# A change to a kernel

A Trainium2 kernel in Tile for eight cores. Each change is traced through the code before it is run; then its result is given, and at the end why.

## The reference

~~~python
import jax, jax.numpy as jnp
from jax import lax
import numpy as np
D_MODEL = 1024
BATCH = 1
SEQ = 512
DEPTH = 1
CHUNK = 64
CONV_W = D_MODEL
CONV_A_K = 3
LRU_W = D_MODEL
LRU_HEADS = 8
LRU_BW = LRU_W // LRU_HEADS
CONV_B_K = 4
LRU_C = 8.0
D_FF = 4 * D_MODEL
N_MOD = 6
N_IN = 3 * CONV_W + 2 * LRU_W + 2 * D_MODEL
EPS = 1e-6
SPLITS = (CONV_W, 2 * CONV_W, 3 * CONV_W, 3 * CONV_W + LRU_W,
          3 * CONV_W + 2 * LRU_W, 3 * CONV_W + 2 * LRU_W + D_MODEL)
kernel_name = "hybrid_shortconv_rglru_sandwich_adaln"
def rms_norm(x, g):
    xf = x.astype(jnp.float32)
    y = xf * lax.rsqrt(jnp.mean(xf * xf, axis=-1, keepdims=True) + EPS)
    return (y * g.astype(jnp.float32)).astype(x.dtype)
def causal_dwconv(x, w, b):
    k_w = w.shape[0]
    s = x.shape[1]
    xp = jnp.pad(x, ((0, 0), (k_w - 1, 0), (0, 0)))
    y = b
    for k in range(k_w):
        y = y + xp[:, k:k + s, :] * w[k]
    return y
def block_diag_linear(x, w, b):
    bsz, s, _ = x.shape
    xh = x.reshape(bsz, s, LRU_HEADS, LRU_BW)
    y = jnp.einsum("bshi,hij->bshj", xh, w).reshape(bsz, s, LRU_W)
    return y + b
def _lin_combine(left, right):
    a1, b1 = left
    a2, b2 = right
    return a1 * a2, a2 * b1 + b2
def chunked_linear_scan(a, b):
    bsz, s, w = a.shape
    n = s // CHUNK
    a_c = a.reshape(bsz, n, CHUNK, w)
    b_c = b.reshape(bsz, n, CHUNK, w)
    a_cum, h_loc = lax.associative_scan(_lin_combine, (a_c, b_c), axis=2)
    def step(h_prev, inp):
        a_k, h_k = inp
        h_full = h_k + a_k * h_prev[:, None, :]
        return h_full[:, -1, :], h_full
    h0 = jnp.zeros((bsz, w), a.dtype)
    _, hs = lax.scan(step, h0, (jnp.swapaxes(a_cum, 0, 1), jnp.swapaxes(h_loc, 0, 1)))
    return jnp.swapaxes(hs, 0, 1).reshape(bsz, s, w)
def rg_lru(x, w_r, b_r, w_i, b_i, lam):
    xf = x.astype(jnp.float32)
    r = jax.nn.sigmoid(block_diag_linear(xf, w_r.astype(jnp.float32), b_r.astype(jnp.float32)))
    i = jax.nn.sigmoid(block_diag_linear(xf, w_i.astype(jnp.float32), b_i.astype(jnp.float32)))
    log_a = -LRU_C * r * jax.nn.softplus(-lam.astype(jnp.float32))
    a = jnp.exp(log_a)
    mult = jnp.sqrt(-jnp.expm1(2.0 * log_a))
    h = chunked_linear_scan(a, mult * (i * xf))
    return h.astype(x.dtype)
def hybrid_mixer(h, w_in, conv_a_w, conv_a_b, w_a_out, conv_b_w, conv_b_b,
                 w_gate_r, b_gate_r, w_gate_i, b_gate_i, lru_lambda, w_b_out, w_o):
    proj = h @ w_in
    b_a, c_a, v_a, x_b, g_b, u_a, u_b = jnp.split(proj, SPLITS, axis=-1)
    y_a = b_a * causal_dwconv(c_a * v_a, conv_a_w, conv_a_b)
    x_b = causal_dwconv(x_b, conv_b_w, conv_b_b)
    y_b = rg_lru(x_b, w_gate_r, b_gate_r, w_gate_i, b_gate_i, lru_lambda) * jax.nn.gelu(g_b)
    m = jax.nn.sigmoid(u_a) * (y_a @ w_a_out) + jax.nn.sigmoid(u_b) * (y_b @ w_b_out)
    return m @ w_o
def sq_relu_mlp(h, w_up, w_down):
    return jnp.square(jax.nn.relu(h @ w_up)) @ w_down
def setup_float32(seed: int = 0) -> dict:
    key = jax.random.key(0)
    ks = jax.random.split(key, 24)
    L, D = DEPTH, D_MODEL
    f32 = jnp.float32
    def nrm(k, shape, scale):
        return jax.random.normal(k, shape, f32) * scale
    u = jax.random.uniform(ks[15], (L, LRU_W), f32, 0.9, 0.999)
    return {
        "x": nrm(ks[0], (BATCH, SEQ, D), 1.0),
        "c": nrm(ks[1], (BATCH, D), 1.0),
        "w_mod": nrm(ks[2], (L, D, N_MOD * D), 0.5 * D ** -0.5),
        "b_mod": nrm(ks[3], (L, N_MOD * D), 0.02),
        "g_pre_mix": 1.0 + nrm(ks[4], (L, D), 0.02),
        "g_post_mix": 1.0 + nrm(ks[5], (L, D), 0.02),
        "w_in": nrm(ks[6], (L, D, N_IN), D ** -0.5),
        "conv_a_w": nrm(ks[7], (L, CONV_A_K, CONV_W), CONV_A_K ** -0.5),
        "conv_a_b": nrm(ks[8], (L, CONV_W), 0.02),
        "w_a_out": nrm(ks[9], (L, CONV_W, D), CONV_W ** -0.5),
        "conv_b_w": nrm(ks[10], (L, CONV_B_K, LRU_W), CONV_B_K ** -0.5),
        "conv_b_b": nrm(ks[11], (L, LRU_W), 0.02),
        "w_gate_r": nrm(ks[12], (L, LRU_HEADS, LRU_BW, LRU_BW), LRU_BW ** -0.5),
        "b_gate_r": nrm(ks[13], (L, LRU_W), 0.02),
        "w_gate_i": nrm(ks[14], (L, LRU_HEADS, LRU_BW, LRU_BW), LRU_BW ** -0.5),
        "b_gate_i": nrm(ks[16], (L, LRU_W), 0.02),
        "lru_lambda": jnp.log(u) - jnp.log1p(-u),
        "w_b_out": nrm(ks[17], (L, LRU_W, D), LRU_W ** -0.5),
        "w_o": nrm(ks[18], (L, D, D), D ** -0.5),
        "g_pre_mlp": 1.0 + nrm(ks[19], (L, D), 0.02),
        "g_post_mlp": 1.0 + nrm(ks[20], (L, D), 0.02),
        "w_mlp_up": nrm(ks[21], (L, D, D_FF), D ** -0.5),
        "w_mlp_down": nrm(ks[22], (L, D_FF, D), D_FF ** -0.5),
    }
def reference_float32(x, c, w_mod, b_mod, g_pre_mix, g_post_mix, w_in, conv_a_w, conv_a_b,
              w_a_out, conv_b_w, conv_b_b, w_gate_r, b_gate_r, w_gate_i, b_gate_i,
              lru_lambda, w_b_out, w_o, g_pre_mlp, g_post_mlp, w_mlp_up, w_mlp_down):
    c_act = jax.nn.silu(c)
    for l in range(DEPTH):
        mod = (c_act @ w_mod[l] + b_mod[l])[:, None, :]
        sh_m, sc_m, gt_m, sh_f, sc_f, gt_f = jnp.split(mod, N_MOD, axis=-1)
        h = rms_norm(x, g_pre_mix[l]) * (1.0 + sc_m) + sh_m
        y = hybrid_mixer(h, w_in[l], conv_a_w[l], conv_a_b[l], w_a_out[l],
                         conv_b_w[l], conv_b_b[l], w_gate_r[l], b_gate_r[l],
                         w_gate_i[l], b_gate_i[l], lru_lambda[l], w_b_out[l], w_o[l])
        x = x + gt_m * rms_norm(y, g_post_mix[l])
        h = rms_norm(x, g_pre_mlp[l]) * (1.0 + sc_f) + sh_f
        y = sq_relu_mlp(h, w_mlp_up[l], w_mlp_down[l])
        x = x + gt_f * rms_norm(y, g_post_mlp[l])
    return x
_drawn_inputs = setup_float32
def setup_float32(seed=0):
    import zlib
    import numpy as np
    out = dict(_drawn_inputs(seed))
    spreads = {}
    factors = {'g_pre_mix': 5.911,
     'g_post_mix': 8.0,
     'conv_a_b': 64.0,
     'conv_b_b': 64.0,
     'b_gate_r': 200.0,
     'b_gate_i': 200.0,
     'g_pre_mlp': 28.139,
     'g_post_mlp': 104.964}
    for name, (base, spread) in spreads.items():
        noise = np.random.default_rng([zlib.crc32(name.encode()), seed]).standard_normal(out[name].shape)
        drawn = base * np.exp(spread * noise) if base else spread * noise
        out[name] = __import__('jax').numpy.asarray(drawn.astype(out[name].dtype))
    for name, factor in factors.items():
        out[name] = (out[name] * factor).astype(out[name].dtype)
    return out
def setup_inputs():
    return {k: jnp.asarray(v).astype(jnp.bfloat16) for k, v in setup_float32(0).items()}
def reference(**inputs):
    out = reference_float32(**{k: v.astype(jnp.float32) for k, v in inputs.items()})
    return jax.tree.map(lambda v: v.astype(jnp.bfloat16), out)
~~~

## The kernel

This version passes the check below.

~~~python
from concourse import mybir
import concourse.bass as bass
from concourse.libnrt import PhysicalAddress, get_dma_mask_from_physical, logical_to_physical_core_id
from concourse.masks import make_identity
AX = ("core_a", "core_b", "hbm")
ACT = mybir.ActivationFunctionType
ALU = mybir.AluOpType
GROUPS = [list(range(8))]
def input_shard_spec():
    last2 = (None, AX)
    return {
        "c": (None, AX),
        "w_mod": (None, AX, None),
        "conv_a_w": (None, None, AX),
        "conv_a_b": last2,
        "conv_b_w": (None, None, AX),
        "conv_b_b": last2,
        "w_gate_r": (None, AX, None, None),
        "b_gate_r": last2,
        "w_gate_i": (None, AX, None, None),
        "b_gate_i": last2,
        "lru_lambda": last2,
        "w_a_out": (None, None, AX),
        "w_b_out": (None, None, AX),
        "w_mlp_up": (None, None, AX),
        "w_mlp_down": (None, AX, None),
    }
def kernel(tc, ins, outs):
    nc = tc.nc
    bf = mybir.dt.bfloat16
    f32 = mybir.dt.float32
    P = 128
    D = 1024
    S = 512
    K = 8
    T = 64
    EPS = 1e-6
    with tc.sbuf_pool(name="sb", bufs=1) as sb, tc.psum_pool(name="ps", bufs=8) as ps:
        def st(shape, dt, name, tag=None):
            return sb.tile(shape, dt, name=name, tag=tag or name)
        def bank(name, shape=None, dt=f32):
            return ps.tile(shape or [P, S], dt, name=name, tag="bank")
        held = {
            "modA": ("ya0", "ya1", "yb0", "yb1", "modB", "m0", "m1", "modC", "h20", "h21"),
            "m1": ("modD", "dn00", "dn01", "dn10"),
            "h21": ("dn11", "out0", "out1"),
        }
        def exchange(name, dst, src, sems=1, behind=None, **kw):
            with tc.collective(replica_groups=GROUPS, shared_outs=[dst], sems=sems, stream=name) as cc:
                r = cc.sems[0]
                inc = cc.remote_dma_broadcast_einops(dst, src, remote_sem=r, **kw)
                trigger = [one for one in nc.cur_bb.bb.instructions if "Trigger" in type(one).__name__][-1]
                cc.wait_inc(r, inc, acquire=[dst])
            if behind is not None:
                tc.add_manual_dep(trigger, behind.name,
                                  mybir.DependencyInfo(mybir.DependencyClass.NoSync, mybir.DependencyReason.SCHED_ONLY),
                                  reason="the later chunk's partial sums first")
            for other in held.pop(name, ()):
                tc.hold_ready_signals(GROUPS, trigger, stream=other)
            return trigger
        def gather(name, dst, src):
            with tc.collective(replica_groups=GROUPS, shared_outs=[dst], sems=1, stream=name) as cc:
                r = cc.sems[0]
                for arm in tc.SwitchCoreId([mybir.EngineType.Pool]):
                    rank = arm.logical % 8
                    base = arm.logical - rank
                    cores = [logical_to_physical_core_id(base + q, arm.node_id_4) for q in range(8)]
                    masks = [get_dma_mask_from_physical(q, cores[0]) for q in cores]
                    root = PhysicalAddress.from_phys(cores[0], node_id=arm.node_id_4)
                    cc.remote_dma(dst[:, rank, :], src, remote_sem=r, pid=root.pnc, routing_id=root.rid, dma_engine_mask=masks[rank])
                    if rank == 0:
                        cc.wait_inc(r, sum(bin(m).count("1") for m in masks), acquire=[dst])
        def after(load, producer):
            tc.add_manual_dep(load.ins, producer.ins.name,
                              mybir.DependencyInfo(mybir.DependencyClass.Sync, mybir.DependencyReason.DATA),
                              reason="load paced behind an exchange")
        with tc.manual_schedule(engines={mybir.EngineType.PE}):
            def order(later, earlier, reason):
                tc.add_manual_dep(later.ins, earlier.ins.name,
                                  mybir.DependencyInfo(mybir.DependencyClass.NoSync, mybir.DependencyReason.SCHED_ONLY),
                                  reason=reason)
            table = {"load": None, "since": []}
            def act_tables(name):
                load = nc.scalar.preload_act_table_set(name)
                for one in table["since"]:
                    order(load, one, "table set still in use")
                table["load"], table["since"] = load, []
            def act(*args, **kw):
                one = nc.scalar.activation(*args, **kw)
                order(one, table["load"], "table set")
                table["since"].append(one)
                return one
            last_load = [None]
            def load(out, in_, gate=None):
                one = nc.sync.dma_start(out=out, in_=in_)
                if last_load[0] is not None:
                    order(one, last_load[0], "load order")
                last_load[0] = one
                if gate is not None:
                    after(one, gate)
                return one
            LNEXP, GELUTANH = "natural_log_exp_and_others", "gelu_apprx_tanh_and_others"
            xt = st([P, 4, D], bf, "xt", "gath")
            def load_x(i):
                load(xt[:, i, :], ins["x"][0][i * P:(i + 1) * P, :])
            act_tables(LNEXP)
            load_x(0)
            cT = st([P, 1], bf, "cT")
            with tc.high_priority():
                nc.gpsimd.dma_start(out=cT[:], in_=ins["c"][0].rearrange("(p j) -> p j", j=1))
            wma = st([P, 2048], bf, "wma")
            load(wma[:], ins["w_mod"][0][:, 0:2048])
            for i in range(1, 4):
                load_x(i)
            pid = nc.sync.partition_id()
            ident = st([P, P], bf, "ident")
            with tc.high_priority():
                make_identity(nc, ident[:])
            w_in = ins["w_in"][0].rearrange("(k p) (s c) -> p k s c", p=P, s=7)
            seg_w = {}
            def load_seg(s, gate=None):
                w = st([P, K, P], bf, f"win{s}")
                seg_w[s] = w
                return load(w[:], w_in[:, :, s, bass.ds(pid * P, P)], gate)
            BA, CA, VA, XB, GB, UA, UB = range(7)
            load_seg(XB)
            class Rows:
                def __init__(self, name, items, gate=None):
                    self.tile = st([P, P], bf, name)
                    self.pos = {}
                    self.name = name
                    pos = 0
                    nc.vector.memset(self.tile[:], 0.0)
                    for item, n, eng in items:
                        src = ins[item][0]
                        src = src if len(src.shape) == 2 else src.rearrange("(t q) -> t q", q=P)
                        row = (load if eng is nc.sync else eng.dma_start)(self.tile[pos:pos + n, :], src)
                        if gate is not None:
                            after(row, gate)
                        self.pos[item] = pos
                        pos += n
                def columns(self):
                    pv = bank(self.name + "_ps", [P, P], bf)
                    nc.tensor.transpose(pv[:], self.tile[:], ident[:])
                    self.cols = st([P, P], f32, self.name + "_cols")
                    self.copied = nc.vector.tensor_copy(self.cols[:], pv[:])
                def __call__(self, item, i=0, n=1):
                    o = self.pos[item] + i
                    return self.cols[:, o:o + n]
            ra = Rows("ra", [("b_mod", 48, nc.scalar), ("g_pre_mix", 8, nc.scalar)])
            ones = st([P, P], bf, "ones")
            nc.vector.memset(ones[:], 1.0)
            epst = st([P, 1], f32, "epst")
            nc.vector.memset(epst[:], EPS)
            tiny = st([P, 1], f32, "tiny")
            nc.vector.memset(tiny[:], 1e-18)
            xb = st([P, S + 3], bf, "xb")
            nc.vector.memset(xb[:, 0:3], 0.0)
            cva = st([P, S + 2], bf, "cva")
            nc.vector.memset(cva[:, 0:2], 0.0)
            filler = st([P, S], bf, "filler")
            nc.vector.memset(filler[:], 0.5)
            o_last = st([P, 8, 256], bf, "o_last")
            Z = 257
            spread = [st([P, 4 * Z], bf, f"spread{i}") for i in range(3)]
            def spots(tile, lo, hi):
                return tile[:].rearrange("p (q z) -> p q z", z=Z)[:, lo:hi, 0:256].rearrange("p q (a t w) -> p q a t w", a=2, w=4)[:, :, :, :, 0]
            ce = st([P, 1], f32, "ce")
            act(ce[:], cT[:], ACT.Exp, scale=-1.0)
            cd = st([P, 1], f32, "cd")
            nc.vector.tensor_scalar_add(cd[:], ce[:], 1.0)
            nc.vector.reciprocal(cd[:], cd[:])
            cact = st([P, 1], bf, "cact")
            nc.vector.tensor_mul(cact[:], cd[:], cT[:])
            mod = st([P, 48], f32, "mod")
            def mod_part(w, n, name):
                pm = bank(name + "_ps", [P, n])
                for t in range(n):
                    nc.tensor.matmul(pm[:, t:t + 1], w[:, t * P:(t + 1) * P], cact[:], start=True, stop=True)
                mine = st([P, n], f32, name + "_mine")
                sent = nc.vector.tensor_copy(mine[:], pm[:])
                got = st([P, 8, n], f32, name + "_got")
                exchange(name, got[:], mine[:], sems=16 if name == "modA" else 1, repeat="R p f -> S p R f")
                return got, sent
            def mod_sum(got, lo, n):
                first = nc.vector.tensor_reduce(mod[:, lo:lo + n], got[:].rearrange("p r f -> p f r"), axis=mybir.AxisListType.X, op=ALU.add)
                nc.vector.tensor_add(mod[:, lo:lo + n], mod[:, lo:lo + n], ra("b_mod", lo, n))
                return first
            scratch = bank("scratch")
            def warm(n):
                for _ in range(n):
                    nc.tensor.matmul(scratch[:], filler[:, 0:P], filler[:], start=True, stop=True)
            xn = st([P, 4, D], bf, "xn")
            ssx = st([P, 4, 2], f32, "ssx")
            rsx = st([P, 4], f32, "rsx")
            junk = st([P, D], bf, "junk")
            junk2 = st([P, D], bf, "junk2")
            pxT = [bank(f"pxT{j}", [P, 2, S], bf) for j in range(4)]
            done = {}
            def x_tile(i):
                F = 512
                ttr = nc.vector.tensor_tensor_reduce(out=junk2[:, F:], in0=xt[:, i, F:], in1=xt[:, i, F:], scale=1.0 / D, scalar=EPS, op0=ALU.mult,
                                               op1=ALU.add, accum_out=ssx[:, i, 1:2])
                if i == 1:
                    order(ttr, modA_sent, "modulation first")
                    order(ttr, ra.copied, "modulation first")
                sq = act(junk[:, 0:F], xt[:, i, 0:F], ACT.Square, accum_out=ssx[:, i, 0:1])
                if i >= 2:
                    order(sq, done[i - 1][0], "one tile after another")
                if i == 2:
                    order(sq, done[i - 1][1], "one tile after another")
                if i == 3:
                    order(ttr, done[1][2], "one tile after another")
                ln = act(rsx[:, i:i + 1], ssx[:, i, 0:1], ACT.Ln, bias=ssx[:, i, 1:2], scale=1.0 / D)
                ex = act(rsx[:, i:i + 1], rsx[:, i:i + 1], ACT.Exp, scale=-0.5)
                norm = nc.vector.tensor_scalar(xn[:, i, :], xt[:, i, :], rsx[:, i:i + 1], None, op0=ALU.mult)
                done[i] = (ln, ex, norm)
                for k in range(K):
                    nc.tensor.transpose(pxT[k // 2][:, k % 2, i * P:(i + 1) * P], xn[:, i, k * P:(k + 1) * P], ident[:])
                return norm
            ra.columns()
            rb = Rows("rb", [("conv_b_w", 4, nc.sync), ("conv_b_b", 1, nc.sync), ("lru_lambda", 1, nc.sync),
                             ("b_gate_r", 1, nc.sync), ("b_gate_i", 1, nc.sync)])
            with tc.high_priority():
                gotA, modA_sent = mod_part(wma, 16, "modA")
            wgr = st([P, P], bf, "wgr")
            wgi = st([P, P], bf, "wgi")
            load_seg(GB, modA_sent)
            load(wgr[:], ins["w_gate_r"][0, 0])
            load(wgi[:], ins["w_gate_i"][0, 0])
            va_load = load_seg(CA)
            for s in (VA, BA, UA, UB):
                load_seg(s)
            xs = st([T, D], bf, "xs")
            C = T // 2
            for h in range(2):
                load(xs[h * C:(h + 1) * C, :], ins["x"][0][bass.ds(pid * C + h * 256, C), :])
            wao = st([P, K, P], bf, "wao")
            load(wao[:], ins["w_a_out"][0].rearrange("(p k) c -> p k c", k=K))
            wbo = st([P, K, P], bf, "wbo")
            load(wbo[:], ins["w_b_out"][0].rearrange("(p k) c -> p k c", k=K))
            wo = st([P, K, D], bf, "wo")
            wup = st([P, K, 512], bf, "wup")
            wo_src = ins["w_o"][0].rearrange("(k p) c -> p k c", p=P)
            def load_wo(i, gate=None):
                load(wo[:, 2 * i:2 * i + 2], wo_src[:, 2 * i:2 * i + 2], gate)
            wmod_part = {}
            def load_mod(name, lo, n, gate=None):
                w = st([P, n * P], bf, name)
                load(w[:], ins["w_mod"][0][:, lo * P:(lo + n) * P], gate)
                wmod_part[name] = w
            load_mod("wmB", 16, 8)
            load_wo(0)
            x_tile(0)
            rc = Rows("rc", [("conv_a_w", 3, nc.gpsimd), ("conv_a_b", 1, nc.gpsimd), ("g_post_mix", 8, nc.gpsimd),
                             ("g_pre_mlp", 8, nc.gpsimd), ("g_post_mlp", 8, nc.gpsimd)], modA_sent)
            warm(5)
            for one in spread:
                nc.gpsimd.memset(one[:], 0.0)
            x_tile(1)
            vx = x_tile(2)
            after(va_load, vx)
            with tc.high_priority():
                mod_sum(gotA, 0, 16)
                g1 = st([P, K], f32, "g1")
                g1_done = nc.vector.scalar_tensor_tensor(g1[:], mod[:, 8:16], 1.0, ra("g_pre_mix", 0, 8), op0=ALU.add, op1=ALU.mult)
            hT = st([P, K, S], bf, "hT")
            def make_h():
                for k in range(K):
                    src = pxT[k // 2][:, k % 2, :]
                    if k in (2, 3, 6):
                        act(hT[:, k, :], src, ACT.Identity, bias=mod[:, k:k + 1], scale=g1[:, k:k + 1])
                    else:
                        nc.vector.tensor_scalar(hT[:, k, :], src, g1[:, k:k + 1], mod[:, k:k + 1], op0=ALU.mult, op1=ALU.add)
            x_tile(3)
            rb.columns()
            order(rb.copied, g1_done, "input first")
            make_h()
            KS = (0, 2, 1, 3, 4, 5, 6, 7)
            def proj(s, p=None, ks=KS):
                p = p or bank(f"proj{s}")
                for k in ks:
                    nc.tensor.matmul(p[:], seg_w[s][:, k, :], hT[:, k, :], start=k == KS[0], stop=k == KS[-1])
                return p
            pxb = proj(XB)
            nc.vector.tensor_copy(xb[:, 3:], pxb[:])
            diag_b = st([P, 4, P], bf, "diag_b")
            for t in range(4):
                dg = (nc.vector if t % 2 else nc.gpsimd).tensor_scalar_mul(diag_b[:, t, :], ident[:], rb("conv_b_w", t))
            lab = st([P, 1], f32, "lab")
            act(lab[:], rb("lru_lambda"), ACT.Abs)
            act(lab[:], lab[:], ACT.Exp, scale=-1.0)
            act(lab[:], lab[:], ACT.Ln, bias=1.0)
            lmx = st([P, 1], f32, "lmx")
            nc.gpsimd.tensor_scalar(lmx[:], rb("lru_lambda"), -1.0, 0.0, op0=ALU.mult, op1=ALU.max)
            csn = st([P, 1], f32, "csn")
            nc.gpsimd.tensor_add(csn[:], lab[:], lmx[:])
            nc.gpsimd.tensor_scalar_mul(csn[:], csn[:], -2.0)
            bgh = st([P, 2], f32, "bgh")
            nc.gpsimd.tensor_scalar_mul(bgh[:], rb("b_gate_r", 0, 2), 0.5)
            nc.gpsimd.memset(o_last[:], 0.0)
            act_tables(GELUTANH)
            pgb = proj(GB, ks=KS[0:3])
            pcb = bank("pcb")
            for t in range(4):
                nc.tensor.matmul(pcb[:], diag_b[:, t, :], xb[:, t:t + S], start=t == 0, stop=t == 3)
            xc = st([P, S], bf, "xc")
            act(xc[:], pcb[:], ACT.Identity, bias=rb("conv_b_b"))
            proj(GB, pgb, KS[3:8])
            pgr = bank("pgr")
            nc.tensor.matmul(pgr[:], wgr[:], xc[:], start=True, stop=True)
            pgi = bank("pgi")
            nc.tensor.matmul(pgi[:], wgi[:], xc[:], start=True, stop=True)
            tr = st([P, S], f32, "tr")
            act(tr[:], pgr[:], ACT.Tanh, bias=bgh[:, 0:1], scale=0.5)
            tn = st([P, S], f32, "tn")
            act(tn[:], tr[:], ACT.Tanh, bias=csn[:], scale=csn[:])
            ti = st([P, S], bf, "ti")
            act(ti[:], pgi[:], ACT.Tanh, bias=bgh[:, 1:2], scale=0.5)
            gg = st([P, S], bf, "gg")
            act(gg[:], pgb[:], ACT.Gelu_apprx_tanh)
            act_tables(LNEXP)
            u = st([P, S], f32, "u")
            nc.vector.tensor_scalar(u[:], tn[:], -1.0, 1.0, op0=ALU.mult, op1=ALU.add)
            ix = st([P, S], f32, "ix")
            nc.vector.scalar_tensor_tensor(ix[:], ti[:], 1.0, xc[:], op0=ALU.add, op1=ALU.mult)
            a = st([P, S], f32, "a")
            nc.vector.reciprocal(u[:], u[:])
            nc.vector.tensor_scalar(a[:], u[:], 2.0, -1.0, op0=ALU.mult, op1=ALU.add)
            ixu = st([P, S], bf, "ixu")
            ixu_done = nc.vector.tensor_mul(ixu[:], ix[:], u[:])
            H = S // 2
            HALF = [slice(h * H, (h + 1) * H) for h in range(2)]
            lm = st([P, S], f32, "lm")
            mul = st([P, S], bf, "mul")
            for c in HALF:
                act(lm[:, c], tn[:, c], ACT.Ln, scale=-1.0, bias=tiny[:])
                act(mul[:, c], lm[:, c], ACT.Exp, scale=0.5)
            act_tables(GELUTANH)
            bb = st([P, S], bf, "bb")
            hs = st([P, S], f32, "hs")
            yb = st([P, S], bf, "yb")
            def branch_b(h):
                c = HALF[h]
                nc.vector.tensor_mul(bb[:, c], mul[:, c], ixu[:, c])
                nc.vector.tensor_tensor_scan(hs[:, c], a[:, c], bb[:, c], 0.0 if h == 0 else hs[:, H - 1:H], op0=ALU.mult, op1=ALU.add)
                done = nc.vector.tensor_mul(yb[:, c], hs[:, c], gg[:, c])
                t = st([P, K, H], bf, f"yb_all{h}")
                exchange(f"yb{h}", t[:], yb[:, c], repeat="R (q k) f -> S (R q) k f", sizes={"k": K})
                return t, done
            pca = proj(CA)
            ca = st([P, S], bf, "ca")
            order(nc.vector.tensor_copy(ca[:], pca[:]), ixu_done, "scan first")
            rc.columns()
            diag = st([P, 3, P], bf, "diag")
            for t in range(3):
                nc.gpsimd.tensor_scalar_mul(diag[:, t, :], ident[:], rc("conv_a_w", t))
            pva = proj(VA)
            yb_all = [None, None]
            yb_all[0], yb0_done = branch_b(0)
            order(nc.vector.tensor_mul(cva[:, 2:], pva[:], ca[:]), yb0_done, "scan first")
            yb_all[1], yb1_done = branch_b(1)
            pba = proj(BA)
            ba = st([P, S], bf, "ba")
            act(ba[:], pba[:], ACT.Copy)
            pcv = bank("pcv")
            for t in range(3):
                nc.tensor.matmul(pcv[:], diag[:, t, :], cva[:, t:t + S], start=t == 0, stop=t == 2)
            ya = st([P, S], bf, "ya")
            ya_all = []
            for h in range(2):
                ya_done = nc.vector.scalar_tensor_tensor(ya[:, HALF[h]], pcv[:, HALF[h]], rc("conv_a_b"), ba[:, HALF[h]], op0=ALU.add, op1=ALU.mult)
                if h == 1:
                    order(ya_done, yb0_done, "halves in turn")
                t = st([P, K, H], bf, f"ya_all{h}")
                exchange(f"ya{h}", t[:], ya[:, HALF[h]], repeat="R (q k) f -> S (R q) k f", sizes={"k": K})
                ya_all.append(t)
            def proj_half(s, h):
                p = bank(f"proj{s}{h}", [P, H])
                for k in range(K):
                    nc.tensor.matmul(p[:], seg_w[s][:, k, :], hT[:, k, HALF[h]], start=k == 0, stop=k == K - 1)
                return p
            def mix_b(h, su):
                pb = bank(f"pb{h}", [P, H])
                for k in range(K):
                    nc.tensor.matmul(pb[:], wbo[:, k, :], yb_all[h][:, k, :], start=k == 0, stop=k == K - 1)
                mb = st([P, H], bf, f"mb{h}")
                nc.vector.tensor_mul(mb[:], pb[:], su[:])
                return mb
            def mix_a_mm(h, pa, ks):
                for k in ks:
                    nc.tensor.matmul(pa[:], wao[:, k, :], ya_all[h][:, k, :], start=k == 0, stop=k == K - 1)
            def mix_a(h, pa, su, mb):
                ma = st([P, H], bf, f"ma{h}")
                nc.vector.tensor_mul(ma[:], pa[:], su[:])
                mm = st([P, 8, C], bf, f"mm{h}")
                done = nc.vector.tensor_add(mm[:].rearrange("p s t -> p (s t)"), ma[:], mb[:])
                t = st([P, 8, C], bf, f"m_in{h}")
                exchange(f"m{h}", t[:], mm[:], rearrange="R p S t -> S p R t")
                return t, done
            def over_k(a):
                return a.unsqueeze(1).to_broadcast([P, K, C])
            def over_t(a):
                return a.unsqueeze(2).to_broadcast([P, K, C])
            m_in = [None, None]
            load_wo(1)
            load_wo(2)
            def gate(s, h):
                pu = proj_half(s, h)
                tu = st([P, H], bf, f"tu{s}{h}")
                act(tu[:], pu[:], ACT.Tanh, scale=0.5)
                su = st([P, H], bf, f"su{s}{h}")
                nc.vector.tensor_scalar(su[:], tu[:], 0.5, 0.5, op0=ALU.mult, op1=ALU.add)
                return su
            sua0 = gate(UA, 0)
            sub0 = gate(UB, 0)
            pxo = bank("pxo", [P, K, T], bf)
            for k in range(K):
                nc.tensor.transpose(pxo[:, k, :], xs[:, k * P:(k + 1) * P], ident[0:T, 0:T])
            xT = st([P, 2, K, C], bf, "xT")
            nc.vector.tensor_copy(xT[:].rearrange("p h k t -> p k h t"), pxo[:].rearrange("p k (h t) -> p k h t", h=2))
            gotB, modB_sent = mod_part(wmod_part["wmB"], 8, "modB")
            sua1 = gate(UA, 1)
            mb0 = mix_b(0, sub0)
            load_wo(3, modB_sent)
            pa0 = bank("pa0", [P, H])
            mix_a_mm(0, pa0, range(K))
            m_in[0], m0_done = mix_a(0, pa0, sua0, mb0)
            load_mod("wmC", 24, 16, m0_done)
            def load_up(i, gate=None):
                load(wup[:, 2 * i:2 * i + 2], ins["w_mlp_up"][0].rearrange("(k p) c -> p k c", p=P)[:, 2 * i:2 * i + 2], gate)
            load_up(0)
            load_up(1)
            sub1 = gate(UB, 1)
            act_tables(LNEXP)
            mb1 = mix_b(1, sub1)
            order(mod_sum(gotB, 16, 8), m0_done, "mixer first")
            ggm = st([P, K], f32, "ggm")
            nc.vector.tensor_mul(ggm[:], mod[:, 16:24], rc("g_post_mix", 0, 8))
            ggm_b = st([P, K, C], bf, "ggm_b")
            nc.vector.tensor_copy(ggm_b[:], over_t(ggm[:]))
            def out_proj(py, h, ks):
                for k in ks:
                    for d in range(K):
                        nc.tensor.matmul(py[:, d, :], wo[:, k, d * P:(d + 1) * P], m_in[h][:, k, :], start=k == 0 and d == 0, stop=k == K - 1 and d == K - 1)
            def sum_sq(sq, name):
                pss = bank(name + "_ss", [P, C])
                for k in range(K):
                    nc.tensor.matmul(pss[:], ones[:], sq[:, k, :], start=k == 0, stop=k == K - 1)
                return pss
            def rstd(pss, name):
                ln = st([P, C], f32, name + "_ln")
                act(ln[:], pss[:], ACT.Ln, bias=epst[:], scale=1.0 / D)
                rs = st([P, C], bf, name + "_rs")
                act(rs[:], ln[:], ACT.Exp, scale=-0.5)
                return rs
            def norm_a(h, py):
                sq2 = st([P, K, C], bf, f"sq2{h}")
                act(sq2[:], py[:], ACT.Square)
                yg = st([P, K, C], bf, f"yg{h}")
                nc.vector.tensor_mul(yg[:], py[:], ggm_b[:])
                return sq2, yg
            def norm_b(h, pss, yg):
                rs2 = rstd(pss, f"n2{h}")
                t2 = st([P, K, C], bf, f"t2{h}")
                nc.vector.tensor_mul(t2[:], yg[:], over_k(rs2[:]))
                x1 = st([P, K, C], bf, f"x1{h}")
                nc.vector.tensor_add(x1[:], t2[:], xT[:, h])
                sq3 = st([P, K, C], bf, f"sq3{h}")
                act(sq3[:], x1[:], ACT.Square)
                return x1, sq3
            def norm_c(h, pss, x1):
                xg = st([P, K, C], bf, f"xg{h}")
                nc.vector.tensor_mul(xg[:], x1[:], g2_b[:])
                rs3 = rstd(pss, f"n3{h}")
                t3 = st([P, K, C], bf, f"t3{h}")
                nc.vector.tensor_mul(t3[:], xg[:], over_k(rs3[:]))
                h2 = st([P, K, C], bf, f"h2{h}")
                done = nc.vector.tensor_add(h2[:], t3[:], sh_b[:])
                t = st([P, 8, K, C], bf, f"h2_all{h}")
                exchange(f"h2{h}", t[:], h2[:], repeat="R p k t -> S p R k t")
                return t, done
            py = [bank(f"py{h}", [P, K, C]) for h in range(2)]
            out_proj(py[0], 0, range(8))
            with tc.high_priority():
                sq2_0, yg_0 = norm_a(0, py[0])
            pa1 = bank("pa1", [P, H])
            mix_a_mm(1, pa1, range(3))
            ss2_0 = sum_sq(sq2_0, "n20")
            gotC, modC_sent = mod_part(wmod_part["wmC"], 16, "modC")
            load_up(2, modC_sent)
            load_up(3)
            mix_a_mm(1, pa1, range(3, K))
            m_in[1], m1_done = mix_a(1, pa1, sua1, mb1)
            with tc.high_priority():
                x1_0, sq3_0 = norm_b(0, ss2_0, yg_0)
            mod_sum(gotC, 24, 16)
            g2 = st([P, K], f32, "g2")
            nc.vector.scalar_tensor_tensor(g2[:], mod[:, 32:40], 1.0, rc("g_pre_mlp", 0, 8), op0=ALU.add, op1=ALU.mult)
            g2_b = st([P, K, C], bf, "g2_b")
            nc.vector.tensor_copy(g2_b[:], over_t(g2[:]))
            sh_b = st([P, K, C], bf, "sh_b")
            nc.vector.tensor_copy(sh_b[:], over_t(mod[:, 24:32]))
            ss3_0 = sum_sq(sq3_0, "n30")
            with tc.high_priority():
                h2_0, h2_done = norm_c(0, ss3_0, x1_0)
            h2_all = [h2_0]
            out_proj(py[1], 1, range(8))
            load_mod("wmD", 40, 8, h2_done)
            wdn = st([P, 4, D], bf, "wdn", "gath")
            for i in range(2):
                load(wdn[:, 2 * i:2 * i + 2], ins["w_mlp_down"][0].rearrange("(k p) c -> p k c", p=P)[:, 2 * i:2 * i + 2])
            sq2_1, yg_1 = norm_a(1, py[1])
            ss2_1 = sum_sq(sq2_1, "n21")
            x1_1, sq3_1 = norm_b(1, ss2_1, yg_1)
            warm(2)
            N = 8 * C
            hid = [st([P, 4, N], bf, f"hid{c}") for c in range(2)]
            part = [[st([P, 8, 4, C], bf, f"part{c}{j}") for j in range(2)] for c in range(2)]
            parts = [[st([P, 8, 4, C], bf, f"parts{c}{j}") for j in range(2)] for c in range(2)]
            def up(c, f):
                p = bank(f"pup{c}{f}", [P, N])
                for k in range(K):
                    nc.tensor.matmul(p[:], wup[:, k, f * P:(f + 1) * P], h2_all[c][:, :, k, :], start=k == 0, stop=k == K - 1)
                r = st([P, N], f32, f"rl{f}")
                act(r[:], p[:], ACT.Relu)
                nc.vector.tensor_mul(hid[c][:, f, :], r[:], p[:])
            def down(c, d, p=None, fs=range(4)):
                p = p or bank(f"pdn{c}{d}", [P, 2, N])
                for e in range(2):
                    for f in fs:
                        nc.tensor.matmul(p[:, e, :], wdn[:, f, (d + e) * P:(d + e + 1) * P], hid[c][:, f, :], start=e == 0 and f == 0, stop=e == 1 and f == 3)
                if fs[-1] == 3:
                    src = p[:].rearrange("p e (s t) -> p s e t", t=C)
                    dst = part[c][d // 4][:, :, d % 4:d % 4 + 2, :]
                    if d % 4:
                        nc.vector.tensor_copy(dst, src)
                    else:
                        act(dst, src, ACT.Copy)
                return p
            def down1(c, d):
                p = bank(f"pdn{c}{d}", [P, N])
                for f in range(4):
                    nc.tensor.matmul(p[:], wdn[:, f, d * P:(d + 1) * P], hid[c][:, f, :], start=f == 0, stop=f == 3)
                src = p[:].rearrange("p (s t) -> p s t", t=C)
                dst = part[c][d // 4][:, :, d % 4, :]
                if d % 2:
                    act(dst, src, ACT.Copy)
                else:
                    nc.vector.tensor_copy(dst, src)
            def send(c, j):
                return exchange(f"dn{c}{j}", parts[c][j][:], part[c][j][:], rearrange="R p S k t -> S p R k t")
            sq4s = st([P, 2, K, 2 * C, 4], bf, "sq4s", "hT")
            sq4 = [sq4s[:, c, :, 0:C, :] for c in range(2)]
            def tail_reduce(c, j):
                py2 = bank(f"py2{c}{j}", [P, 4, C])
                for r in range(8):
                    nc.tensor.matmul(py2[:].rearrange("p k t -> p (k t)"), ident[:], parts[c][j][:, r].rearrange("p k t -> p (k t)"), start=r == 0, stop=r == 7)
                act(sq4[c][:, 4 * j:4 * j + 4], py2[:].unsqueeze(3).to_broadcast([P, 4, C, 4]), ACT.Square)
                nc.vector.tensor_copy(spots(spread[c], 2 * j, 2 * j + 2), py2[:].rearrange("p (q a) t -> p q a t", a=2))
            def quarters(out, tile, rhs):
                for k in range(K):
                    nc.tensor.matmul(out[:, k % 2, :], tile[:, k * P:(k + 1) * P], rhs(k), start=k == 0, stop=k == K - 1)
            def tail_out(c):
                pss = bank(f"ss4{c}", [P, 1])
                for k in range(K):
                    nc.tensor.matmul(pss[:], sq4[c][:, k].rearrange("p t w -> p (t w)"), ones[:, 0:1], start=k == 0, stop=k == K - 1)
                po = bank(f"po{c}", [P, 2, P])
                quarters(po, spread[c], lambda k: dgf[:, k, :])
                ln = st([P, 1], f32, f"ln4{c}")
                act(ln[:], pss[:], ACT.Ln, bias=epst[:], scale=1.0 / D)
                rs = st([P, 1], f32, f"rs4{c}")
                act(rs[:], ln[:], ACT.Exp, scale=-0.5)
                of = st([P, 256], bf, f"of{c}")
                return po, rs, of
            def tail_send(c, po, rs, of):
                nc.vector.scalar_tensor_tensor(of[:], po[:].rearrange("p a b -> p (a b)"), rs[:], x1t[c][:], op0=ALU.mult, op1=ALU.add)
                ov = outs[0][0].rearrange("(c r t) (q e) -> c (t q) r e", c=2, t=C, q=4)
                if c == 0:
                    o_all = st([P, 8, 256], bf, "o_all0")
                    exchange("out0", o_all[:], of[:], behind=last_sent, repeat="R p f -> S p R f")
                else:
                    o_all = o_last
                    gather("out1", o_all[:], of[:])
                nc.sync.dma_start(out=ov[c], in_=o_all[:])
            up(0, 0)
            up(0, 1)
            ss3_1 = sum_sq(sq3_1, "n31")
            h2_all.append(norm_c(1, ss3_1, x1_1)[0])
            up(0, 2)
            up(0, 3)
            x1 = [x1_0, x1_1]
            x1t = []
            for c in range(2):
                p = bank(f"x1t_ps{c}", [P, 2, P])
                nc.gpsimd.tensor_copy(spots(spread[2], 0, 4), x1[c][:].rearrange("p (q a) t -> p q a t", a=2))
                quarters(p, spread[2], lambda k: ident[:])
                t = st([P, 256], bf, f"x1t{c}")
                nc.vector.tensor_copy(t[:], p[:].rearrange("p a b -> p (a b)"))
                x1t.append(t)
            gotD, _ = mod_part(wmod_part["wmD"], 8, "modD")
            mod_sum(gotD, 40, 8)
            ggf = st([P, K], f32, "ggf")
            nc.vector.tensor_mul(ggf[:], mod[:, 40:48], rc("g_post_mlp", 0, 8))
            dgf = st([P, K, P], bf, "dgf", "win0")
            for k in range(K):
                act(dgf[:, k, :], ident[:], ACT.Copy, scale=ggf[:, k:k + 1])
            down(0, 0)
            down(0, 2)
            send(0, 0)
            up(1, 0)
            down(0, 4)
            down(0, 6)
            send(0, 1)
            for f in range(1, 4):
                up(1, f)
            tail_reduce(0, 0)
            p0 = down(1, 0, None, range(3))
            p2 = down(1, 2, None, range(3))
            down(1, 0, p0, range(3, 4))
            down(1, 2, p2, range(3, 4))
            send(1, 0)
            tail_reduce(0, 1)
            down(1, 4)
            to = tail_out(0)
            down1(1, 6)
            down1(1, 7)
            last_sent = send(1, 1)
            tail_send(0, *to)
            warm(2)
            tail_reduce(1, 0)
            warm(4)
            tail_reduce(1, 1)
            tail_send(1, *tail_out(1))
~~~

## The check

Each version is built for the chip and then run in the instruction-level simulator with its race detector on. The run must end, and the outputs must be finite and agree with the reference within bounds. A version can fail by a data race, a semaphore race, a deadlock, NaN or inf, wrong values, a read of memory that it has not written, or a refusal by the build. The simulator fills memory that was never written with NaN and refuses most reads of bytes that still belong to an earlier tile. Tile gives a tile its slot at its first write; tiles of one tag take their slots in the order in which the code first writes them, while other ready work may be reordered; a deadlock over slots is found when the kernel is built.

## Change 1, to the kernel above

~~~diff
--- before.py
+++ after.py
@@ -286,7 +286,7 @@
             nc.vector.tensor_copy(xb[:, 3:], pxb[:])
             diag_b = st([P, 4, P], bf, "diag_b")
             for t in range(4):
-                dg = (nc.vector if t % 2 else nc.gpsimd).tensor_scalar_mul(diag_b[:, t, :], ident[:], rb("conv_b_w", t))
+                dg = nc.vector.tensor_scalar_mul(diag_b[:, t, :], ident[:], rb("conv_b_w", t))
             lab = st([P, 1], f32, "lab")
             act(lab[:], rb("lru_lambda"), ACT.Abs)
             act(lab[:], lab[:], ACT.Exp, scale=-1.0)
@@ -298,7 +298,6 @@
             nc.gpsimd.tensor_scalar_mul(csn[:], csn[:], -2.0)
             bgh = st([P, 2], f32, "bgh")
             nc.gpsimd.tensor_scalar_mul(bgh[:], rb("b_gate_r", 0, 2), 0.5)
-            nc.gpsimd.memset(o_last[:], 0.0)
             act_tables(GELUTANH)
             pgb = proj(GB, ks=KS[0:3])
             pcb = bank("pcb")
@@ -306,11 +305,12 @@
                 nc.tensor.matmul(pcb[:], diag_b[:, t, :], xb[:, t:t + S], start=t == 0, stop=t == 3)
             xc = st([P, S], bf, "xc")
             act(xc[:], pcb[:], ACT.Identity, bias=rb("conv_b_b"))
-            proj(GB, pgb, KS[3:8])
+            proj(GB, pgb, KS[3:5])
             pgr = bank("pgr")
             nc.tensor.matmul(pgr[:], wgr[:], xc[:], start=True, stop=True)
             pgi = bank("pgi")
             nc.tensor.matmul(pgi[:], wgi[:], xc[:], start=True, stop=True)
+            proj(GB, pgb, KS[5:8])
             tr = st([P, S], f32, "tr")
             act(tr[:], pgr[:], ACT.Tanh, bias=bgh[:, 0:1], scale=0.5)
             tn = st([P, S], f32, "tn")
@@ -320,29 +320,30 @@
             gg = st([P, S], bf, "gg")
             act(gg[:], pgb[:], ACT.Gelu_apprx_tanh)
             act_tables(LNEXP)
-            u = st([P, S], f32, "u")
-            nc.vector.tensor_scalar(u[:], tn[:], -1.0, 1.0, op0=ALU.mult, op1=ALU.add)
-            ix = st([P, S], f32, "ix")
-            nc.vector.scalar_tensor_tensor(ix[:], ti[:], 1.0, xc[:], op0=ALU.add, op1=ALU.mult)
+            ix = st([P, S], bf, "ix")
+            ix_done = nc.vector.scalar_tensor_tensor(ix[:], ti[:], 1.0, xc[:], op0=ALU.add, op1=ALU.mult)
             a = st([P, S], f32, "a")
-            nc.vector.reciprocal(u[:], u[:])
-            nc.vector.tensor_scalar(a[:], u[:], 2.0, -1.0, op0=ALU.mult, op1=ALU.add)
-            ixu = st([P, S], bf, "ixu")
-            ixu_done = nc.vector.tensor_mul(ixu[:], ix[:], u[:])
+            csn2 = st([P, 1], f32, "csn2")
+            csn2_done = nc.gpsimd.tensor_scalar_mul(csn2[:], csn[:], 2.0)
+            order(nc.gpsimd.memset(o_last[:], 0.0), csn2_done, "small columns first")
             H = S // 2
             HALF = [slice(h * H, (h + 1) * H) for h in range(2)]
             lm = st([P, S], f32, "lm")
             mul = st([P, S], bf, "mul")
             for c in HALF:
-                act(lm[:, c], tn[:, c], ACT.Ln, scale=-1.0, bias=tiny[:])
-                act(mul[:, c], lm[:, c], ACT.Exp, scale=0.5)
+                one = act(a[:, c], tr[:, c], ACT.Exp, scale=csn2[:], bias=csn2[:])
+                if c.start:
+                    order(one, mul_done, "halves in turn")
+                act(lm[:, c], tn[:, c], ACT.Ln, scale=-0.25, bias=tiny[:])
+                mul_done = act(mul[:, c], lm[:, c], ACT.Exp, scale=0.5)
             act_tables(GELUTANH)
             bb = st([P, S], bf, "bb")
             hs = st([P, S], f32, "hs")
             yb = st([P, S], bf, "yb")
             def branch_b(h):
                 c = HALF[h]
-                nc.vector.tensor_mul(bb[:, c], mul[:, c], ixu[:, c])
+                nc.vector.scalar_tensor_tensor(bb[:, c], a[:, c], 1.0, ix[:, c], op0=ALU.add, op1=ALU.mult)
+                nc.vector.tensor_mul(bb[:, c], mul[:, c], bb[:, c])
                 nc.vector.tensor_tensor_scan(hs[:, c], a[:, c], bb[:, c], 0.0 if h == 0 else hs[:, H - 1:H], op0=ALU.mult, op1=ALU.add)
                 done = nc.vector.tensor_mul(yb[:, c], hs[:, c], gg[:, c])
                 t = st([P, K, H], bf, f"yb_all{h}")
@@ -350,7 +351,7 @@
                 return t, done
             pca = proj(CA)
             ca = st([P, S], bf, "ca")
-            order(nc.vector.tensor_copy(ca[:], pca[:]), ixu_done, "scan first")
+            order(nc.vector.tensor_copy(ca[:], pca[:]), ix_done, "scan first")
             rc.columns()
             diag = st([P, 3, P], bf, "diag")
             for t in range(3):
~~~

### Trace

1. Hunks in order.
 - `diag_b`: all four scalings go to the Vector engine; buffer `diag_b` [128,4,128] bf16.
 - `o_last` memset leaves its place after `bgh`.
 - `proj(GB)`: tail `KS[3:8]` becomes `KS[3:5]`, then the `pgr` and `pgi` matmuls, then `KS[5:8]`; PSUM tag "bank".
 - Gate math: `u` and `ixu` go; `ix` becomes bf16; `csn2` [128,1] f32 is new; the memset is reinserted behind `csn2_done`; `a` is now a ScalarE Exp per half, ordered by `mul_done`; Ln scale is -0.25.
 - `branch_b`: `bb` is made by two Vector instructions.
 - `ca` copy is ordered behind `ix_done` instead of `ixu_done`.

2. `diag_b`. The old odd trips (t=1,3) already ran `nc.vector.tensor_scalar_mul(diag_b[:, t, :], ident[:], rb("conv_b_w", t))`, so t=0 and t=2 use an operand form already built: bf16 SBUF in, f32 [P,1] pointer scalar, bf16 SBUF out, all from partition 0. The four `pcb` matmuls read `diag_b[:, t, :]`, and Tile derives a PE wait on the Vector writes. `dg` has no later reader. Nothing is lost here.

3. `proj(GB)` split. KS = (0,2,1,3,4,5,6,7). First call: 0,2,1, with start at k=0. Second: 3,4. Third: 5,6,7, with stop at k=7. Eight distinct k values, one start, one stop. Can the start flags of `pcb`, `pgr` and `pgi` clear the open `pgb` group? The Trainium skill on PSUM says that `first_mm` clears bits over the whole 2 KiB bank in the quadrants written. Each of these tiles is [128,512] f32 = 2048 bytes, its own bank, so `pgb` keeps its bits while `pgr` and `pgi` start theirs.

4. Does the longer life of `pgb` starve the bank slots? PE follows program order. `pxb` needs all eight `hT` slices, so the readers of `pxT0..3` are independent of later PE work and free those slots. `scratch` stays live to the late `warm` calls: 1. Then `pgb` 2, `pcb` 3, `pgr` 4, `pgi` 5, `projCA` 6, `rc_ps` 7, `projVA` 8. First-write order is unchanged. `projBA` then needs a release: `pcb` is released by `xc`, `pgr` by `tr`, `pgi` by `ti`, `pgb` by `gg`, and the last PE input of any of them is `KS[5:8]`, which stands before `projCA`. No release waits for a PE instruction placed after the allocation that needs it.

5. Is the algebra intact? `csn` = -2·softplus(-lam). With r = (1+tr)/2, log_a = -8·r·softplus = 2·csn·(1+tr). `csn2` = 2·csn, and `act(a[:, c], tr[:, c], ACT.Exp, scale=csn2[:], bias=csn2[:])` gives exp(csn2·tr + csn2) = exp(log_a), the decay wanted. `tn` = tanh(csn·(1+tr)) = tanh(log_a/2).

6. The multiplier: 1-a² = -4tn/(1-tn)², so sqrt(1-a²) = 2·sqrt(-tn)/(1-tn), and 1/(1-tn) = (a+1)/2. The wanted input is sqrt(1-a²)·0.5·(ti+1)·xc = 0.5·sqrt(-tn)·(a+1)·ix. New `mul` = sqrt(-0.25·tn + 1e-18) = 0.5·sqrt(-tn), then `bb` = (a+1)·ix, then mul·bb. Both factors of two are accounted for: the -0.25 halves the root exactly where `u` doubled into a+1.

7. Can Ln see a negative? Its argument is negative only if tn > 4e-18; before the limit was 1e-18, so the guard is looser. At tr = -1 the affine gives 0 in one fused multiply-add, hence a ≈ 1 and Ln(1e-18), the same floor as before. With softplus(-lam) roughly between 0.001 and 0.1, log_a lies above about -0.9, so Exp neither overflows nor vanishes.

8. Rounding. Formerly `ixu`, `mul` and `bb` were bf16. Now `ix`, `mul`, the intermediate `bb` and the final `bb` are. That is about one bf16 rounding more per element, near 2^-9 relative; the scan's `a` and `hs` remain f32. The reciprocal route for `a` is replaced by the spline Exp, whose error the Trainium skill on ScalarE puts at most 165 ULP over [1,2) measured, far below a bf16 step.

9. In-place `nc.vector.tensor_mul(bb[:, c], mul[:, c], bb[:, c])`: does it read what it overwrites? Output and input have identical addresses and step, with no shifted overlap, and a two-tensor op has no 2-port mode, so element j is read before it is written. Its read of `bb` follows the preceding Vector write, a RAW that Tile tracks with a semaphore. Inputs start in the same quadrant.

10. `csn2`: the writer is GpSimd, after `csn` on the same partitions, hence the same cores, with Tile's dependency on top. Reader: ScalarE, for which Tile emits the wait. Passing the same [P,1] f32 tile as scale and bias is the form `tn` uses with `csn`. `tr` has its sole write before, and its slot is not shared.

11. Loop over HALF. Trip 0: slice start 0 is falsy, so `mul_done` is not read before assignment. Trip 1: start 256, `order(one, mul_done)` uses trip 0's Exp. Resulting ScalarE chain: Exp a0, Ln, Exp mul0, Exp a1, and so on. Does any of trip 0 depend on trip 1? No; `lm[:, 0:256]` needs only `tn`. All of these sit after the `LNEXP` load and before the next `GELUTANH` load through `table["since"]`, so neither Exp nor Ln can run under the Gelu set.

12. Moved `o_last` memset. First consumer is `gather("out1", ...)`, traced far later with `shared_outs=[dst]`; its ready signals are also held behind the `h21` trigger. The memset is still the first write and is traced before the gather, so its dependency survives. It stands behind `csn2_done`, whose inputs are `rb` columns and early ScalarE work, none of which needs the memset or a later exchange. No cycle on GpSimd.

13. Ordering of `ca`: `ix_done` exists and needs only `ti` and `xc`. The `ca` copy can therefore precede the scan. It frees `projCA` earlier and feeds only `cva`, which remains behind `yb0_done`; `yb0_done` needs `a`, `mul`, `ix`, `gg`, none produced from `pca`. No remaining line names `u`, `ixu` or `ixu_done`. SBUF shrinks: `u` 2048 and `ixu` 1024 bytes leave, `ix` halves, one padded column arrives.

14. Weighing: no fault found. The riskiest new access is ScalarE's read of `csn2` freshly written by GpSimd while the memset follows; Tile's tracked read-after-write closes it, and `order(..., csn2_done, ...)` only orders the memset. What remains is the one extra bf16 rounding against unseen bounds. The version is expected to pass.

Verdict before the run: it passes the check (chance of passing: 91 in 100).

### Result

The version passed the check.

## Why change 1 passed

A near version gave wrong values:

~~~text
AssertionError: relative error 9.963224e-02 > 2e-2
assert 0.09963223709505843 < 0.02
~~~

From that version to this one:

~~~diff
--- before.py
+++ after.py
@@ -335,5 +335,5 @@
                 if c.start:
                     order(one, mul_done, "halves in turn")
-                act(lm[:, c], tn[:, c], ACT.Ln, scale=-1.0, bias=tiny[:])
+                act(lm[:, c], tn[:, c], ACT.Ln, scale=-0.25, bias=tiny[:])
                 mul_done = act(mul[:, c], lm[:, c], ACT.Exp, scale=0.5)
             act_tables(GELUTANH)
~~~

The multiplier and the decay change form together, so the likeliest break was a lost factor of two. In the old code `u` = 1/(1-tn), `mul` = sqrt(-tn), and `bb` = mul·ix·u. The new `branch_b` puts `a`+1 where `u` stood. Since `a` = 2u-1, `a`+1 is 2u, so `mul` must halve. `act(lm[:, c], tn[:, c], ACT.Ln, scale=-0.25, bias=tiny[:])` followed by Exp at scale 0.5 gives 0.5·sqrt(-tn), and 0.5·sqrt(-tn)·2u·ix equals the old product.

The near version differs only in `scale=-1.0` on that line. Its `mul` is sqrt(-tn), so every `bb` and, the scan being linear in `bb` from a zero start, every `hs` comes out doubled: finite values, and the message reports a relative error of 9.963224e-02 against 2e-2.

The rule is the code's algebra. The Trainium skill supplies that ACTIVATE computes func(scale·in + bias).

The decay is right as well: `csn2` = 2·`csn`, so Exp of csn2·tr + csn2 is exp(log_a), matching the reference. The numerical run was in the simulator; a chip run is not run.

The trace in hindsight. The forecast was right. Step 6 decided it: it pairs the -0.25 with the doubling in a+1, exactly the scale the near version lacks. Step 5's decay, step 7's limit of 4e-18 and step 3's eight k values recount correctly.

Step 11 overstates an order: "Resulting ScalarE chain: Exp a0, Ln, Exp mul0, Exp a1". Only PE is under `manual_schedule`; the code forces Ln before its own Exp, and Exp a1 behind `mul_done`, while Exp a0 and Ln of trip 0 have no edge between them. The table-set conclusion does not need that chain.

Step 14 ranks the `csn2` read as riskiest; the scale was the more fragile spot. The result settles step 14's doubt about the extra bf16 rounding, counted in step 8, against the bound.

To carry over. When an algebraic rewrite replaces one factor by a multiple of it, as `u` by `a`+1, recompute the whole product and find the line that absorbs the constant, including constants placed under a root through a Ln scale.
